# A change to a kernel

A Trainium2 kernel in raw Bass. Each change is traced through the code before it is run; then its result is given, and at the end why.

## The inputs

From the reference program:

~~~python
D_MODEL = 1024
BATCH = 1
SEQ = 1024
DEPTH = 1
DEC_BATCH = 8
DEC_SEQ = 1
PAST_LEN = 2048
PAGE_SIZE = 128
HEAD_DIM = 64
NSA_HEADS = 8
NSA_GROUPS = 2
HPG = NSA_HEADS // NSA_GROUPS
ROT_DIM = HEAD_DIM // 4
ROPE_THETA = 500000.0
CMP_BLK = 32
CMP_STRIDE = 16
CMP_HID = HEAD_DIM
SLC_BLK = 64
N_SEL = 16
WINDOW = 512
Q_BLK = 128
HG_HEADS = 4
HG_FDIM = 128
HG_IDIM = 128
HG_CHUNK = 64
D_FF = 2816
CONV_W = 3
EPS = 1e-6
NEG = -1e30
NSA_WIDTH = NSA_HEADS * HEAD_DIM
KV_WIDTH = NSA_GROUPS * HEAD_DIM
HG_FWIDTH = HG_HEADS * HG_FDIM
HG_IWIDTH = HG_HEADS * HG_IDIM
IN_SPLITS = (NSA_WIDTH, KV_WIDTH, KV_WIDTH, KV_WIDTH, KV_WIDTH, KV_WIDTH, KV_WIDTH, 3 * NSA_HEADS,
             HG_FWIDTH, HG_FWIDTH, HG_IWIDTH, HG_IWIDTH, D_MODEL, D_MODEL)
N_IN = sum(IN_SPLITS)
kernel_name = 'nsa_hgrn2_gated_hybrid_step'
~~~

The reference program's inputs, by name, type and shape:

~~~text
x_prompt: float32 [1, 1024, 1024]
x_sample: float32 [8, 1, 1024]
cache_cmp_k: float32 [1, 160, 128, 2, 64]
cache_cmp_v: float32 [1, 160, 128, 2, 64]
cache_slc_k: float32 [1, 160, 128, 2, 64]
cache_slc_v: float32 [1, 160, 128, 2, 64]
cache_win_k: float32 [1, 8, 512, 2, 64]
cache_win_v: float32 [1, 8, 512, 2, 64]
state_hgrn: float32 [1, 8, 4, 128, 128]
state_ffn_conv: float32 [1, 8, 2, 2816]
page_table: int32 [8, 16]
c_prompt: float32 [1, 1024]
c_sample: float32 [8, 1024]
ada_w: float32 [1, 1024, 6144]
ada_b: float32 [1, 6144]
norm_attn: float32 [1, 1024]
norm_ffn: float32 [1, 1024]
w_in: float32 [1, 1024, 5400]
q_gain: float32 [1, 64]
k_gain: float32 [1, 3, 64]
cmp_w1: float32 [1, 2, 2048, 64]
cmp_w2: float32 [1, 2, 64, 64]
cmp_pe: float32 [1, 2, 32, 64]
hg_lb: float32 [2, 512]
hg_norm: float32 [1, 128]
w_br_nsa: float32 [1, 512, 1024]
w_br_hg: float32 [1, 512, 1024]
w_out: float32 [1, 1024, 1024]
w_up: float32 [1, 1024, 5632]
conv_w: float32 [1, 3, 2816]
conv_b: float32 [1, 2816]
w_down: float32 [1, 2816, 1024]
~~~

## The kernel

This version passes the check below. Parts that the changes do not touch are left out, as marked.

~~~python
import math
import numpy as np
import concourse.bass as bass
import concourse.mybir as mybir
F32 = mybir.dt.float32
F32R = mybir.dt.float32r
BF16 = mybir.dt.bfloat16
I32 = mybir.dt.int32
U32 = mybir.dt.uint32
U8 = mybir.dt.uint8
ALU = mybir.AluOpType
ACT = mybir.ActivationFunctionType
AX = mybir.AxisListType
P = 128
D = 1024
KT = D // P
SEQ = 1024
NB = 8
TOK = SEQ + NB
TT = SEQ // P
CH = TOK // 3
HD = 64
NH = 8
NG = 2
HPG = NH // NG
# ... lines 26 to 37 left out
WIN = 512
HGH = 4
DFF = 2816
FT = DFF // P
EPS = 1e-6
X3 = 4128
NEG = -1e30
SCALE = HD ** -0.5
C_Q, C_KC, C_VS, C_GATE, C_HQ, C_HF, C_HI, C_HG, C_GA, C_GB = (
    0, 512, 896, 1280, 1304, 1816, 2328, 2840, 3352, 4376)
SH1, SC1, G1, SH2, SC2, G2 = (KT * i for i in range(6))
class Core:
    pass
class Unit:
    def __init__(self, kind, t, h, lo, n, last):
        self.kind, self.t, self.h, self.lo, self.n, self.last = kind, t, h, lo, n, last
def rows_of(t):
    return P if t < TT else NB
class Chain:
    def __init__(self, sem):
        self.sem, self.base, self.n, self.per = sem, 0, 0, None
    def link(self, eng, ins):
        self.n += 1
        ins.then_inc(self.sem, 1)
        eng.wait_ge(self.sem, self.base + self.n)
    def enter(self, i, per):
        self.before = self.base + self.n
# ... lines 65 to 71 left out
    add = np.zeros((P, 2, P), np.float32)
# ... lines 73 to 81 left out
    rope = np.concatenate([cos, cos, sin, sin], axis=1).astype(np.float32)
# ... lines 83 to 121 left out
    s.xT, s.xT_r = view(x, 0, KT, TOK), x_short(0, KT, TOK)
    s.h_raw, h_short = region("hT", KT * TOK)
    s.hT = h_short(0, KT, TOK)
    s.ring, s.ring_short = region("ring", 8192)
    s.work, s.work_short = region("work", 25904)
    s.ident = sb("ident", [P, P], F32)
    s.identb = sb("identb", [P, P], BF16)
    s.ones = sb("ones", [P, P], F32)
    s.add = sb("add", [P, 2, P], BF16)
    s.rope = sb("rope", [P, TT + 1, 32], F32)
    s.gain = sb("gain", [P, 4, HD], F32)
    s.vec = sb("vec", [P, 80], F32)
    s.conv = sb("conv", [P, 4, FT], F32)
    s.mod = sb("mod", [P, 6 * KT, NB + 1], F32)
    s.A1 = sb("A1", [P, KT, NB + 1], F32)
    s.A2 = sb("A2", [P, KT, NB + 1], F32)
    s.cT = sb("cT", [P, KT, NB + 1], F32)
    s.eps = sb("eps", [P, 1], F32)
    s.gidx = sb("gidx", [P, NB], U32)
    s.psall = nc.alloc_psum_tensor("psall", [P, 8 * 512], F32)
    s.ps = [s.psall[:, 512 * i:512 * (i + 1)] for i in range(8)]
    s.stage_sems = []
    def sem(name):
        s.stage_sems.append(nc.alloc_semaphore(name))
        return s.stage_sems[-1]
    s.sem = sem
    s.dve_chain = Chain(nc.alloc_semaphore("dve_chain"))
    s.act_chain = Chain(nc.alloc_semaphore("act_chain"))
# ... lines 150 to 161 left out
def wait(eng, sem, value):
    if not isinstance(value, int) or value > 0:
        eng.wait_ge(sem, value)
# ... lines 165 to 177 left out
def bc(ap, shape):
    return ap.to_broadcast(list(shape))
def high(eng, hi, src):
    return eng.tensor_copy(hi, src)
def low(eng, lo, src, hi):
    return eng.tensor_tensor(lo, src, hi, ALU.subtract)
def product(pe, out, w, x, first, last):
    pe.matmul(out, w[0], x[0], start=first, stop=False)
    pe.matmul(out, w[0], x[1], start=False, stop=False)
    return pe.matmul(out, w[1], x[0], start=False, stop=last)
class Norm:
    def __init__(self, s, name, A, shift, t, lo, sq, logs, rstd, part, banks):
        self.s, self.A, self.shift, self.t, self.lo = s, A, shift, t, lo
        self.sq, self.logs, self.rstd, self.part, self.banks = sq, logs, rstd, part, banks
        self.squared, self.summed, self.rstd_ready = (s.sem(f"{name}_{x}") for x in ("squared", "summed", "rstd"))
        self.scaled, self.hi_ready, self.ready = (s.sem(f"{name}_{x}") for x in ("scaled", "hi", "ready"))
# ... lines 194 to 196 left out
    def sum(self, pe, k):
        pe.wait_ge(self.squared, k + 1)
        for c in range(3):
            last = pe.matmul(self.s.ps[self.banks[c]][:, 0:CH], self.s.ones[:, :], self.sq[k % 2][:, c * CH:(c + 1) * CH],
                             start=(k == 0), stop=(k == KT - 1))
        last.then_inc(self.summed, 1)
    def root(self, act):
        s = self.s
        act.wait_ge(self.summed, KT)
        for c in range(3):
            last = act.activation(self.logs[:, c * CH:(c + 1) * CH], s.ps[self.banks[c]][:, 0:CH], ACT.Ln,
                                  bias=s.eps[:, 0:1], scale=1.0 / D)
        s.act_chain.link(act, last)
        act.activation(self.rstd, self.logs, ACT.Exp, scale=-0.5).then_inc(self.rstd_ready, 1)
        act.wait_ge(self.rstd_ready, 1)
    def take_high(self, act):
        s = self.s
        for k in range(KT):
            act.wait_ge(self.scaled, k + 1)
            act.activation(s.hT[:, k, 0:SEQ], self.t[:, k, 0:SEQ], ACT.Identity,
                           bias=s.mod[:, self.shift + k, 0:1]).then_inc(self.hi_ready, 1)
    def scale_and_take_low(self, v):
        s, ch, t = self.s, self.s.dve_chain, self.t
# ... lines 220 to 226 left out
        def take_low(k):
            v.wait_ge(self.hi_ready, k + 1)
            v.scalar_tensor_tensor(out=self.lo[:, k, 0:SEQ], in0=t[:, k, 0:SEQ], scalar=s.mod[:, self.shift + k, 0:1],
                                   in1=s.hT[:, k, 0:SEQ], op0=ALU.add, op1=ALU.subtract).then_inc(self.ready, 1)
        for k in range(KT):
            v.scalar_tensor_tensor(out=t[:, k, 0:SEQ], in0=s.xT[:, k, 0:SEQ], scalar=self.A[:, k, 0:1],
                                   in1=self.rstd[:, 0:SEQ], op0=ALU.mult, op1=ALU.mult).then_inc(self.scaled, 1)
# ... lines 234 to 401 stand in the diff
                                        bc(s.vec[:, first:end].unsqueeze(2), (P, n, 9)), ALU.add))
def scale_gain(s, v, A, scale, gain):
    ch = s.dve_chain
    ch.link(v, v.tensor_scalar(A[:, :, :], s.mod[:, scale:scale + KT, :], 1.0, None, ALU.add))
    ch.link(v, v.tensor_tensor(A[:, :, :], A[:, :, :], bc(s.vec[:, gain:gain + KT].unsqueeze(2), (P, KT, 9)), ALU.mult))
class TokenMajorWeights:
# ... lines 408 to 417 stand in the diff
        eng.dma_start(self.raw[g], self.w_in[:, :, c:c + w]).then_inc(self.loaded[g], 16)
# ... lines 419 to 433 stand in the diff
        self.s = s
        self.kx = [s.ring_short(7168, SEQ), s.work_short(24880, SEQ)]
        self.ka = [s.work_short(12384, SEQ), s.work_short(13416, SEQ)]
        self.rounded = [s.ring_short(6144, SEQ), s.work_short(6176, SEQ)]
        self.raw = [s.ksT, s.kwT]
# ... lines 439 to 471 left out
class CompressInputs:
    def __init__(self, s, T):
        self.s, self.T = s, T
        self.rows = [view(s.work, 2048 * a, CMP_STRIDE, P) for a in range(2)]
# ... lines 476 to 494 left out
    def index(self, v):
        ch = self.s.dve_chain
        v.wait_ge(self.paged, 32)
# ... lines 498 to 504 stand in the diff
    F = 21576
    sq = [view(s.work, F + 512 * i, 512) for i in range(2)]
    stat = [view(s.work, F + 1024 + 64 * i, 64) for i in range(2)]
    rot = [view(s.work, F + 1152 + 256 * i, 256) for i in range(2)]
# ... lines 509 to 515 stand in the diff
    copied = s.sem("t_copied")
    sent = [s.sem(f"t_sent{i}") for i in range(3)]
    sent_v = s.sem("t_sent_v")
# ... lines 519 to 526 stand in the diff
                weights.load(pool, g)
                weights.take_low(pool, g)
            pool.wait_ge(mm, 3 * NT)
            pool.wait_ge(turn_read, 3 * NT)
            splits.round_keys(pool, 1)
            pool.wait_ge(splits.k_round, 2)
            for part in range(2):
# ... lines 534 to 539 stand in the diff
                n = rows_of(t)
                st = qn[u % 3]
                sp.wait_ge(normed, u + 1)
# ... lines 543 to 576 left out
        def _(pe):
            def turn(u):
# ... lines 579 to 586 left out
                if g == 0:
                    for j in range(HPG):
                        last = pe.transpose(out[:, j * P:j * P + n], qn[u % 3][0:n, j * P:(j + 1) * P],
                                            s.ident[0:n, 0:n])
                else:
# ... lines 592 to 611 stand in the diff
                        if k == 0:
                            modulation.turn(pe, 3)
# ... lines 614 to 627 stand in the diff
            def evacuate(u):
                g, t = u // NT, u % NT
                n = rows_of(t)
                act.wait_ge(turned, u + 1)
                cols = slice(t * P, t * P + n)
                if g == 0:
                    src = view(s.ps[6 + u % 2], 0, HPG, P)[:, :, 0:n]
                    act.activation(s.qT[:, :, cols], src, ACT.Copy).then_inc(turn_read, 1)
# ... lines 636 to 641 stand in the diff
                norm.take_high(act, k)
            for u in range(UNITS):
# ... lines 644 to 646 left out
                act.wait_ge(mm, u + 1)
                if g == 3:
# ... lines 649 to 656 stand in the diff
                    if u == 3 * NT + 3:
                        act.wait_ge(copied, 3 * NT)
                        splits.keep_late(act)
                        splits.high_values(act, 0)
                    if u == 3 * NT + 5:
                        act.wait_ge(sent_v, 16 * (NT + WIN // P + 1))
                        splits.high_values(act, 1)
                    continue
                if u >= 2:
                    act.wait_ge(summed, u - 1)
                if g == 0:
                    act.activation(sq[u % 2][0:n, :], ps[0:n, :], ACT.Square).then_inc(squared, 1)
                elif g == 1:
                    if u >= NT + 3:
                        act.wait_ge(sent[u % 3], 16 * 3 * ((u - NT) // 3))
                    act.activation(qn[u % 3][0:n, P:2 * P], ps[0:n, P:2 * P], ACT.Copy)
                    act.activation(sq[u % 2][0:n, 0:384], ps[0:n, 0:384], ACT.Square).then_inc(squared, 1)
                else:
                    act.activation(s.vkv[0:n, t, :, :], ps[0:n, 0:512].rearrange("p (a c) -> p a c", a=2)[:, :, 0:P],
                                   ACT.Copy)
                    act.activation(s.gates[0:n, t, :], ps[0:n, 384:408], ACT.Exp, scale=-1.0)
                    act.activation(sq[u % 2][0:n, 0:P], ps[0:n, P:2 * P], ACT.Square).then_inc(squared, 1)
# ... lines 679 to 686 stand in the diff
                                            scale=1.0 / HD))
                act.activation(st[0:n, 16:24], st[0:n, 8:16], ACT.Exp, scale=-0.5).then_inc(rstd_ready, 1)
# ... lines 689 to 708 stand in the diff
                ps, st, sqt = s.ps[u % n_psum], stat[u % 2], sq[u % 2]
                if g == 0:
                    kinds, heads, gain, out = NG, HPG, 0, qn[u % 3]
                elif g == 1:
                    kinds, heads, gain, out = 2, NG, 1, qn[u % 3]
                else:
                    kinds, heads, gain, out = 1, NG, 3, qn[u % 3]
# ... lines 716 to 720 left out
                sums = st[0:n, 0:kinds * heads].rearrange("p (k h) -> p k h", k=kinds)
# ... lines 722 to 724 left out
                rstd = st[0:n, 16:16 + kinds * heads].rearrange("p (k h) -> p k h", k=kinds).unsqueeze(3)
# ... lines 726 to 754 left out
def stage_compress(nc, s, T, splits, inputs):
    R = 4096
    rows, w1, pe_rows, prompt_in = inputs.rows, inputs.w1, inputs.pe_rows, inputs.prompt_in
# ... lines 758 to 765 left out
    rows_in = [s.sem(f"c_rows{a}") for a in range(2)]
    turned, mixed, made = s.sem("c_turned"), s.sem("c_mixed"), s.sem("c_made")
    evac_a, evac_v = s.sem("c_evac_a"), s.sem("c_evac_v")
    lift, summed, gelu, placed = s.sem("c_lift"), s.sem("c_summed"), s.sem("c_gelu"), s.sem("c_placed")
# ... lines 770 to 794 left out
        def _(sp):
            for i in range(3):
                sp.dma_start(w2[0:HD, i, :], T["cmp_w2"][0, i // 2]).then_inc(w2_in, 16)
# ... lines 798 to 908 left out
def stage_prompt_attention(nc, s, T, splits):
    PROB = 6656
# ... lines 911 to 931 left out
    scored, maxed, exped, inverted, normed = (s.sem(f"a_{n}") for n in ("scored", "maxed", "exped", "inverted", "normed"))
    cmp_masked, cmp_inverted, cmp_normed = s.sem("a_cmp_masked"), s.sem("a_cmp_inverted"), s.sem("a_cmp_normed")
    turned, high_done, low_done, pv = s.sem("a_turned"), s.sem("a_high"), s.sem("a_low"), s.sem("a_pv")
    o_half, o_done, o_moved = s.sem("a_o_half"), s.sem("a_o_done"), [s.sem(f"a_o_moved_{e}") for e in "pav"]
    units, tiles, items = [], [], []
    at = 0
# ... lines 938 to 977 left out
    def of_items(name, after, before=None, picked=("cmp", "head")):
# ... lines 979 to 1002 left out
        def _(sp):
            sp.dma_start(cmp_add_f, T["c_cmp_add"]).then_inc(masks_in, 16)
            sp.dma_start(cmp_mul, T["c_cmp_mul"]).then_inc(masks_in, 16)
# ... lines 1006 to 1267 left out
    rows = view(s.work, X3, 2048)[0:ROWS]
# ... lines 1269 to 1291 left out
    turned, hi_done, lo_done, scored = (s.sem(f"d_{n}") for n in ("turned", "hi", "lo", "scored"))
# ... lines 1293 to 1582 left out
        self.raw = view(s.work, 9288, KT, P)
        self.hi, self.lo = s.work_short(8256, KT, P), s.work_short(9288, KT, P)
        self.loaded, self.cut, self.split = s.sem("h_loaded"), s.sem("h_cut"), s.sem("h_split")
        self.w_in = T["w_in"][0].rearrange("(k p) n -> p k n", p=P)
    def load(self, sp):
        sp.dma_start(self.raw, self.w_in[:, :, C_HF:C_HF + P]).then_inc(self.loaded, 16)
    def take_high(self, v):
        v.wait_ge(self.loaded, 16)
        high(v, self.hi, self.raw).then_inc(self.cut, 1)
    def take_low(self, v):
        v.wait_ge(self.cut, 1)
        low(v, self.lo, self.raw, self.hi).then_inc(self.split, 1)
# ... lines 1595 to 1597 left out
    raw = [view(s.ring, 2048 * i + 1024, KT, P) for i in range(2)]
# ... lines 1599 to 1603 left out
    S = view(s.ring, 7168, TT, P)
# ... lines 1605 to 1611 left out
    dec, dec_d, ssq, rstd, lnv = (st[:, 24 + 8 * i:32 + 8 * i] for i in range(5))
    od, sqd, lnd, rstd_d, part = (st[:, 64 + 8 * i:72 + 8 * i] for i in range(5))
    w_loaded = [s.sem(f"g_w{i}") for i in range(2)]
    cut, split = s.sem("g_cut"), s.sem("g_split")
    masks_in, lb_sub, lb_exp = s.sem("g_masks"), s.sem("g_lb_sub"), s.sem("g_lb_exp")
    projected, evac = s.sem("g_projected"), s.sem("g_evac")
# ... lines 1618 to 1663 left out
            def take_low(j):
                pool.wait_ge(cut, j)
                low(pool, w_lo[j % 2], raw[j % 2], w_hi[j % 2]).then_inc(split, 1)
# ... lines 1667 to 2043 left out
        self.raw = [view(t, at + 2048, 2, KT, P) for t, at in ((s.ring, 0), (s.work, 16512))]
        self.hi, self.lo = ([short(at + o, 2, KT, P) for short, at in ((s.ring_short, 0), (s.work_short, 16512))]
                            for o in (0, 2048))
        self.w_br = [view(t, at + 4096, 2, 4, P) for t, at in ((s.ring, 0), (s.work, 16512))]
        self.loaded = [s.sem(f"x_loaded{i}") for i in range(2)]
        self.cut, self.split = s.sem("x_cut"), s.sem("x_split")
# ... lines 2050 to 2058 left out
    def take_high(self, v, h, value):
        v.wait_ge(self.loaded[h], value)
        high(v, self.hi[h], self.raw[h]).then_inc(self.cut, 1)
    def take_low(self, pool, h):
        pool.wait_ge(self.cut, h + 1)
        low(pool, self.lo[h], self.raw[h], self.hi[h]).then_inc(self.split, 1)
    def load(self, sp, n, h):
        for branch, c in enumerate((C_GA, C_GB)):
            sp.dma_start(self.raw[h][:, branch], self.w_in[:, :, bass.ds(c + n * P, P)]).then_inc(self.loaded[h], 16)
def stage_mix(nc, s, T, gate_weights):
    ada = T["ada_w"].rearrange("(k p) n -> p k n", p=P)
    raw, w_hi, w_lo, loaded = gate_weights.raw, gate_weights.hi, gate_weights.lo, gate_weights.loaded
    w_br, cut, split = gate_weights.w_br, gate_weights.cut, gate_weights.split
# ... lines 2072 to 2082 left out
            def load(n, h):
                gate_weights.load(sp, n, h)
                gate_weights.load_branches(sp, n, h)
# ... lines 2086 to 2100 left out
        def _(pool):
            gate_weights.take_low(pool, 1)
            with pool.Fori(1, KT // 2) as i:
                for h in range(2):
                    pool.wait_ge(cut, 2 * i + h + 1)
                    low(pool, w_lo[h], raw[h], w_hi[h]).then_inc(split, 1)
# ... lines 2107 to 2183 left out
    raw = [view(s.ring, 2048 * i + 1024, KT, P) for i in range(2)]
# ... lines 2185 to 2187 left out
    x_in, cut, split = s.sem("w_x_in"), s.sem("w_cut"), s.sem("w_split")
# ... lines 2189 to 2193 left out
        def _(sp):
            for n in range(2):
                sp.dma_start(raw[n], w[:, :, n * P:(n + 1) * P]).then_inc(loaded[n], 16)
            sp.dma_start(s.xT[:, :, :], T["x_spill"]).then_inc(x_in, 16)
            for n in range(2, KT):
                sp.wait_ge(made, 3 * (n - 1))
                sp.dma_start(raw[n % 2], w[:, :, n * P:(n + 1) * P]).then_inc(loaded[n % 2], 16)
        @block.gpsimd
        def _(pool):
            for n in range(KT):
                if n == 1:
                    for k in range(2, KT, 3):
                        pool.wait_ge(mix_cut, k + 1)
                        low(pool, mix_lo[:, k, :], mix[:, k, :], mix_hi[:, k, :]).then_inc(mix_ready_p, 1)
                pool.wait_ge(cut, n + 1)
                low(pool, w_lo[n % 2], raw[n % 2], w_hi[n % 2]).then_inc(split, 1)
# ... lines 2210 to 2236 left out
        def _(act):
            for k in range(KT):
                act.activation(mix_hi[:, k, :], mix[:, k, :], ACT.Copy).then_inc(mix_cut, 1)
            for n in range(KT):
                act.wait_ge(added, 3 * n + 3)
                norm.square(act, n)
            norm.root(act)
# ... lines 2244 to 2273 left out
        self.raw = [view(s.ring, 4096 * f + 2048, 2, KT, P) for f in range(2)]
        self.split = [[s.ring_short(4096 * f + 2048 * i, 2, KT, P) for i in range(2)] for f in range(2)]
        self.rows = view(s.work, 19208, DFF)
        self.loaded, self.rows_in = [s.sem(f"f_up_in{i}") for i in range(2)], s.sem("f_rows_in")
        self.w_up = T["w_up"].rearrange("(k p) n -> p k n", p=P)
        self.state = T["state_ffn_conv"]
    def load(self, sp, f, h):
        for part in range(2):
            sp.dma_start(self.raw[h][:, part], self.w_up[:, :, bass.ds(part * DFF + f * P, P)]).then_inc(self.loaded[h], 16)
# ... lines 2283 to 2286 left out
def stage_ffn(nc, s, T, up_weights, norm):
    GR = FT // 2
    w_dn = T["w_down"].rearrange("(g e p) n -> p (g e) n", e=2, p=P)
    hi, lo = s.hT, s.work_short(0, KT, TOK)
# ... lines 2291 to 2297 left out
    rows = up_weights.rows
# ... lines 2299 to 2306 left out
    buf_out, turned, copied, out = s.sem("f_buf_out"), s.sem("f_turned"), s.sem("f_copied"), s.sem("f_out")
    u_read, v_read, silu_done, conv_a, conv_v = (s.sem(f"f_{n}") for n in ("u_read", "v_read", "silu", "conv_a", "conv_v"))
    conv = s.conv[:, :, :].rearrange("p j f -> p (j f)")
    x = s.xT
    def groups(eng, body, per=None, ch=None):
# ... lines 2312 to 2320 left out
    with nc.Block() as block:
# ... lines 2322 to 2450 left out
        def _(v):
# ... lines 2452 to 2493 left out
            def body(g, par, up, down, more=True):
# ... lines 2495 to 2510 left out
                if down:
                    for n in range(KT):
                        for c in range(3):
# ... lines 2514 to 2518 left out
                            at = x[:, n, c * CH:c * CH + m]
# ... lines 2520 to 2539 left out
def stage_output(nc, s, T):
    y = [view(s.ring, 1024 * i, D) for i in range(2)]
    turned, done = s.sem("o_turned"), [s.sem("o_done_v"), s.sem("o_done_a")]
    sent = [s.sem(f"o_sent{i}") for i in range(2)]
    with nc.Block() as block:
# ... lines 2545 to 2562 left out
        def _(v):
            copy_half(v, v.tensor_copy, 0)
        @block.scalar
        def _(act):
            copy_half(act, lambda o, i: act.activation(o, i, ACT.Copy), 1)
        @block.sync
        def _(sp):
            for t in range(TT + 1):
# ... lines 2571 to 2573 left out
                sp.dma_start(dst, y[t % 2][0:rows_of(t), :]).then_inc(sent[t % 2], 16)
            for b in range(2):
                sp.wait_ge(sent[b], 16 * len(range(b, TT + 1, 2)))
class FirstNorm:
    def __init__(self, s):
# ... lines 2579 to 2585 stand in the diff
            sp.dma_start(T["x_spill"][:, 2 * i:2 * i + 2, :], self.s.xT[:, 2 * i:2 * i + 2, :]).then_inc(self.spilled[i], 16)
    def scale(self, v, k):
        s, x = self.s, self.x[:, k, 0:SEQ]
        v.tensor_scalar(x, x, s.A1[:, k, 0:1], s.mod[:, SH1 + k, 0:1], ALU.mult, ALU.add).then_inc(self.scaled, 1)
# ... lines 2590 to 2600 stand in the diff
        ch.link(v, v.tensor_tensor(x, x, s.A1[:, :, 1:NB + 1], ALU.mult))
# ... lines 2602 to 2616 stand in the diff
        self.summed, self.moved, self.turned = s.sem("m_summed"), s.sem("m_moved"), s.sem("m_turned")
    def load(self, sp, p, h):
        ks, c = slice(4 * h, 4 * h + 4), self.chunk[p] * P
        sp.dma_start(self.panel[p][:, ks, :], self.ada[:, ks, c:c + 512]).then_inc(self.loaded[p][h], 16)
    def sum(self, pe, p, h):
        wait(pe, self.moved, p - 1)
        pe.wait_ge(self.loaded[p][h], 16)
        for k in range(4 * h, 4 * h + 4):
            last = pe.matmul(self.acc[p], self.s.cT[:, k, :], self.panel[p][:, k, :], start=(k == 0), stop=(k == KT - 1))
        if h:
            last.then_inc(self.summed, 1)
    def move(self, act, p):
        act.wait_ge(self.summed, p + 1)
        act.activation(self.rows[p][0:NB + 1, :], self.acc[p], ACT.Copy).then_inc(self.moved, 1)
    def turn(self, pe, p):
        pe.wait_ge(self.moved, p + 1)
        for i in range(4):
            last = pe.transpose(self.columns[p][:, 9 * i:9 * i + 9], self.rows[p][0:NB + 1, i * P:(i + 1) * P],
                                self.s.ident[0:NB + 1, 0:NB + 1])
        last.then_inc(self.turned, 1)
    def finish(self, v, p, panels):
        first = self.chunk[p]
        v.wait_ge(self.turned, p + panels)
        finish_modulation(self.s, v, first, first + 4 * panels, self.s.ps[(0, 0, 1, 5)[p]])
# ... lines 2641 to 2649 stand in the diff
    forget_weights = ForgetWeights(s, T)
    stage_decode_attention(nc, s, T, forget_weights)
    gate_weights = GateWeights(s, T)
    stage_hgrn(nc, s, T, forget_weights, gate_weights)
    stage_mix(nc, s, T, gate_weights)
    norm = Norm(s, "n2", s.A2, SH2, view(s.work, 0, KT, TOK), s.work_short(0, KT, TOK),
# ... lines 2656 to 2675 left out
    arrays, T = {}, {}
# ... lines 2677 to 2680 left out
        T[name] = nc.dram_tensor(f"in_{name}", a.shape, mybir.dt.from_np(a.dtype), kind="ExternalInput").ap()
    for name, shape in _OUTS:
        T[name] = nc.dram_tensor(f"out_{name}", shape, F32, kind="ExternalOutput").ap()
# ... lines 2684 to 2693 left out
~~~

## The check

Each version is built for the chip and then run in the instruction-level simulator with its race detector on. The run must end, and the outputs must be finite and agree with the reference within bounds. A version can fail by a data race, a semaphore race, a deadlock, NaN or inf, wrong values, a read of memory that it has not written, or a refusal by the build. The simulator fills memory that was never written with NaN and refuses most reads of bytes that still belong to an earlier tile.

## Change 1, to the kernel above

~~~diff
--- before.py
+++ after.py
@@ -234,168 +234,147 @@
             if k >= 1:
                 take_low(k - 1)
         take_low(KT - 1)
-def stage_modulation(nc, s, T, norm, projections, modulation):
+def first_programs(s, T, norm, projections, modulation):
     x_tm = view(s.work, 0, TT + 1, D)
     rows = view(s.work, 9216, P)
     crow = view(s.work, 9344, P)
     c_tm = view(s.work, 9472, D)
     add_f = view(s.work, 10496, 2, P)
     diag = view(s.work, 10752, TT + 1, P)
-    junk = view(s.work, 23720, D)
+    junk = s.psall[:, 0:D]
     sums, logs, rstd = (view(s.work, 24744 + 16 * i, TT + 1) for i in range(3))
     spread_ps, spread_dec = s.psall[:, 1024:2048], s.ps[4][:, 0:NB]
-    c_in, rows_in, s.late_in = s.sem("m_c_in"), s.sem("m_rows_in"), s.sem("m_late_in")
+    c_in, rows_in, late_in = s.sem("m_c_in"), s.sem("m_rows_in"), s.sem("m_late_in")
     x_in = [s.sem(f"m_x_in{i}") for i in range(4)]
     tr_done, ready = s.sem("m_tr_done"), s.sem("m_cT_ready")
-    evac_v, evac_a, squared = s.sem("m_evac_v"), s.sem("m_evac_a"), s.sem("m_squared")
-    ones_set, root, diag_ready, spread = (s.sem(f"m_{n}") for n in ("ones", "root", "diag", "spread"))
+    evac, squared = s.sem("m_evac"), s.sem("m_squared")
+    ones_set, root, diag_ready, spread, normed = (s.sem(f"m_{n}") for n in ("ones", "root", "diag", "spread", "normed"))
     NGRP = 2 * (TT + 1)
-    by_act = [g for g in range(NGRP) if g % 3 == 2]
-    by_dve = [g for g in range(NGRP) if g % 3 != 2]
-    def pair_of(t):
-        return min(t // 2, 3)
-    def evacuated(eng, g):
-        if g in by_act:
-            eng.wait_ge(evac_a, by_act.index(g) + 1)
-        else:
-            eng.wait_ge(evac_v, 3 + by_dve.index(g) + 1)
-    def evacuate_all(eng):
-        eng.wait_ge(evac_v, 3 + len(by_dve))
-        eng.wait_ge(evac_a, len(by_act))
-    with nc.Block() as block:
-        @block.sync
-        def _(sp):
-            sp.dma_start(s.ident[:, :], T["c_ident"]).then_inc(c_in, 16)
-            sp.dma_start(c_tm[0:1, :], T["c_prompt"]).then_inc(c_in, 16)
-            sp.dma_start(c_tm[1:NB + 1, :], T["c_sample"]).then_inc(c_in, 16)
-            modulation.load(sp, 0, 0)
-            modulation.load(sp, 0, 1)
-            for i in range(4):
-                sp.dma_start(x_tm[:, 2 * i:2 * i + 2, :],
-                             T["x_prompt"][0, 2 * i * P:(2 * i + 2) * P].rearrange("(t p) d -> p t d", p=P)).then_inc(x_in[i], 16)
-            sp.dma_start(x_tm[0:NB, TT, :], T["x_sample"].rearrange("b t d -> (b t) d")).then_inc(x_in[3], 16)
-            for p in (1, 2):
-                for h in range(2):
-                    modulation.load(sp, p, h)
-            sp.wait_ge(tr_done, 3 + NGRP)
-            sp.wait_ge(squared, TT + 1)
-            projections.load(sp, 0)
-            for h in range(2):
-                modulation.load(sp, 3, h)
-            evacuate_all(sp)
-            norm.spill(sp, T)
-        @block.gpsimd
-        def _(pool):
-            pool.dma_start(add_f, T["c_add"]).then_inc(s.late_in, 16)
-            pool.dma_start(s.rope[:, 0:TT, :], T["c_rope"][0:SEQ].rearrange("(t p) c -> p t c", p=P)).then_inc(s.late_in, 16)
-            pool.dma_start(s.rope[0:NB, TT, :], T["c_rope"][SEQ:TOK]).then_inc(s.late_in, 16)
-            pool.dma_start(s.gain[:, 0, :], T["q_gain"].partition_broadcast(P).rearrange("p a d -> p (a d)")).then_inc(s.late_in, 16)
-            pool.dma_start(s.gain[:, 1:4, :], T["k_gain"][0].partition_broadcast(P)).then_inc(s.late_in, 16)
-            projections.take_low(pool, 0)
-        @block.scalar
-        def _(act):
-            act.preload_act_table_set("natural_log_exp_and_others")
-            act.dma_start(rows[0:48, :], T["ada_b"][0].rearrange("(r p) -> r p", p=P)).then_inc(rows_in, 16)
-            act.dma_start(rows[48:56, :], T["norm_attn"][0].rearrange("(r p) -> r p", p=P)).then_inc(rows_in, 16)
-            act.dma_start(rows[56:64, :], T["norm_ffn"][0].rearrange("(r p) -> r p", p=P)).then_inc(rows_in, 16)
-            act.dma_start(rows[64:72, :], T["hg_lb"].rearrange("a (r p) -> (a r) p", p=P)).then_inc(rows_in, 16)
-            act.dma_start(rows[72:73, :], T["hg_norm"]).then_inc(rows_in, 16)
-            act.dma_start(crow[0:66, :], T["conv_w"][0].rearrange("j (r p) -> (j r) p", p=P)).then_inc(rows_in, 16)
-            act.dma_start(crow[66:88, :], T["conv_b"][0].rearrange("(r p) -> r p", p=P)).then_inc(rows_in, 16)
-            act.wait_ge(ones_set, 1)
-            for t in range(TT + 1):
-                n = rows_of(t)
-                act.wait_ge(x_in[pair_of(t)], 32 if pair_of(t) == 3 else 16)
-                s.act_chain.link(act, act.activation(junk[0:n, :], x_tm[0:n, t, :], ACT.Square, accum_out=sums[0:n, t:t + 1]))
-                act.nop().then_inc(squared, 1)
-                for g in (2 * t, 2 * t + 1):
-                    if g in by_act:
-                        half = g % 2
-                        act.wait_ge(tr_done, 4 + g)
-                        act.activation(s.xT[:, 4 * half:4 * half + 4, t * P:t * P + n],
-                                       view(s.ps[2 + g % 4], 0, 4, P)[:, :, 0:n], ACT.Copy).then_inc(evac_a, 1)
-                if t == 3:
-                    modulation.move(act, 0)
-            s.act_chain.link(act, act.activation(logs, sums, ACT.Ln, bias=s.eps[:, 0:1], scale=1.0 / D))
-            act.activation(rstd, logs, ACT.Exp, scale=-0.5).then_inc(root, 1)
-            modulation.move(act, 1)
-            projections.take_first_high(act, 0)
-            modulation.move(act, 2)
-            projections.take_first_high(act, 1)
-        @block.tensor
-        def _(pe):
-            pe.wait_ge(c_in, 48)
-            for k in range(KT):
-                last = pe.transpose(s.ps[1][:, 9 * k:9 * k + 9], c_tm[0:9, k * P:(k + 1) * P], s.ident[0:9, 0:9])
+    def wait_x(eng, t):
+        i = min(t // 2, 3)
+        eng.wait_ge(x_in[i], 32 if i == 3 else 16)
+    def sync(sp):
+        sp.dma_start(s.ident[:, :], T["c_ident"]).then_inc(c_in, 16)
+        sp.dma_start(c_tm[0:1, :], T["c_prompt"]).then_inc(c_in, 16)
+        sp.dma_start(c_tm[1:NB + 1, :], T["c_sample"]).then_inc(c_in, 16)
+        modulation.load(sp, 0, 0)
+        modulation.load(sp, 0, 1)
+        for i in range(4):
+            sp.dma_start(x_tm[:, 2 * i:2 * i + 2, :],
+                         T["x_prompt"][0, 2 * i * P:(2 * i + 2) * P].rearrange("(t p) d -> p t d", p=P)).then_inc(x_in[i], 16)
+        sp.dma_start(x_tm[0:NB, TT, :], T["x_sample"].rearrange("b t d -> (b t) d")).then_inc(x_in[3], 16)
+        modulation.load(sp, 1, 0)
+        modulation.load(sp, 1, 1)
+        projections.load(sp, 0)
+        for p in (2, 3):
+            modulation.load(sp, p, 0)
+            modulation.load(sp, p, 1)
+        sp.wait_ge(evac, 3 + NGRP)
+        norm.spill(sp, T)
+    def gpsimd(pool):
+        pool.dma_start(add_f, T["c_add"]).then_inc(late_in, 16)
+        pool.dma_start(s.rope[:, 0:TT, :], T["c_rope"][0:SEQ].rearrange("(t p) c -> p t c", p=P)).then_inc(late_in, 16)
+        pool.dma_start(s.rope[0:NB, TT, :], T["c_rope"][SEQ:TOK]).then_inc(late_in, 16)
+        pool.dma_start(s.gain[:, 0, :], T["q_gain"].partition_broadcast(P).rearrange("p a d -> p (a d)")).then_inc(late_in, 16)
+        pool.dma_start(s.gain[:, 1:4, :], T["k_gain"][0].partition_broadcast(P)).then_inc(late_in, 16)
+    def scalar(act):
+        act.preload_act_table_set("natural_log_exp_and_others")
+        act.dma_start(rows[0:48, :], T["ada_b"][0].rearrange("(r p) -> r p", p=P)).then_inc(rows_in, 16)
+        act.dma_start(rows[48:56, :], T["norm_attn"][0].rearrange("(r p) -> r p", p=P)).then_inc(rows_in, 16)
+        act.dma_start(rows[56:64, :], T["norm_ffn"][0].rearrange("(r p) -> r p", p=P)).then_inc(rows_in, 16)
+        act.dma_start(rows[64:72, :], T["hg_lb"].rearrange("a (r p) -> (a r) p", p=P)).then_inc(rows_in, 16)
+        act.dma_start(rows[72:73, :], T["hg_norm"]).then_inc(rows_in, 16)
+        act.dma_start(crow[0:66, :], T["conv_w"][0].rearrange("j (r p) -> (j r) p", p=P)).then_inc(rows_in, 16)
+        act.dma_start(crow[66:88, :], T["conv_b"][0].rearrange("(r p) -> r p", p=P)).then_inc(rows_in, 16)
+        act.wait_ge(ones_set, 1)
+        act.wait_ge(ready, 1)
+        for t in range(TT + 1):
+            n = rows_of(t)
+            wait_x(act, t)
+            s.act_chain.link(act, act.activation(junk[0:n, :], x_tm[0:n, t, :], ACT.Square, accum_out=sums[0:n, t:t + 1]))
+        act.nop().then_inc(squared, 1)
+        s.act_chain.link(act, act.activation(logs, sums, ACT.Ln, bias=s.eps[:, 0:1], scale=1.0 / D))
+        act.activation(rstd, logs, ACT.Exp, scale=-0.5).then_inc(root, 1)
+        modulation.move(act, 0)
+        act.wait_ge(tr_done, 3 + NGRP)
+        projections.take_first_high(act)
+        for p in (1, 2):
+            modulation.move(act, p)
+    def tensor(pe):
+        pe.wait_ge(c_in, 48)
+        for k in range(KT):
+            last = pe.transpose(s.ps[1][:, 9 * k:9 * k + 9], c_tm[0:9, k * P:(k + 1) * P], s.ident[0:9, 0:9])
+        last.then_inc(tr_done, 1)
+        pe.wait_ge(ready, 1)
+        for h in range(2):
+            modulation.sum(pe, 0, h)
+        pe.wait_ge(rows_in, 112)
+        pe.transpose(s.ps[2][:, 0:73], rows[0:73, :], s.ident[0:73, 0:73]).then_inc(tr_done, 1)
+        pe.transpose(s.ps[3][:, 0:88], crow[0:88, :], s.ident[0:88, 0:88]).then_inc(tr_done, 1)
+        for g in range(NGRP):
+            t, half = g // 2, g % 2
+            n = rows_of(t)
+            wait_x(pe, t)
+            pe.wait_ge(evac, 3 if g < 4 else 3 + g - 3)
+            for j in range(4):
+                k = 4 * half + j
+                last = pe.transpose(s.ps[2 + g % 4][:, j * P:j * P + n], x_tm[0:n, t, k * P:(k + 1) * P],
+                                    s.ident[0:n, 0:n])
             last.then_inc(tr_done, 1)
-            pe.wait_ge(ready, 1)
-            for h in range(2):
-                modulation.sum(pe, 0, h)
-            pe.wait_ge(rows_in, 112)
-            pe.transpose(s.ps[2][:, 0:73], rows[0:73, :], s.ident[0:73, 0:73]).then_inc(tr_done, 1)
-            pe.transpose(s.ps[3][:, 0:88], crow[0:88, :], s.ident[0:88, 0:88]).then_inc(tr_done, 1)
-            for g in range(NGRP):
-                t, half = g // 2, g % 2
-                n = rows_of(t)
-                pe.wait_ge(x_in[pair_of(t)], 32 if pair_of(t) == 3 else 16)
-                if g < 2:
-                    pe.wait_ge(evac_v, 3)
-                elif g >= 4:
-                    evacuated(pe, g - 4)
-                for j in range(4):
-                    k = 4 * half + j
-                    last = pe.transpose(s.ps[2 + g % 4][:, j * P:j * P + n], x_tm[0:n, t, k * P:(k + 1) * P],
-                                        s.ident[0:n, 0:n])
-                last.then_inc(tr_done, 1)
-            modulation.sum(pe, 1, 0)
-            evacuate_all(pe)
-            pe.wait_ge(diag_ready, 1)
-            for t in range(TT):
-                pe.matmul(spread_ps[:, t * P:(t + 1) * P], s.ones[:, :], diag[:, t, :], start=True, stop=True)
-            pe.matmul(spread_dec, s.ones[:, :], diag[:, TT, 0:NB], start=True, stop=True).then_inc(spread, 1)
-            modulation.sum(pe, 1, 1)
-            modulation.sum(pe, 2, 0)
-            modulation.turn(pe, 0)
-            modulation.turn(pe, 1)
-            modulation.sum(pe, 2, 1)
-            modulation.sum(pe, 3, 0)
-            modulation.turn(pe, 2)
-            modulation.sum(pe, 3, 1)
-        @block.vector
-        def _(v):
-            ch = s.dve_chain
-            v.memset(s.ones[:, :], 1.0)
-            v.memset(sums, 1.0)
-            v.memset(s.eps[:, :], EPS).then_inc(ones_set, 1)
-            v.wait_ge(tr_done, 1)
-            v.tensor_copy(s.cT[:, :, :], view(s.ps[1], 0, KT, 9)).then_inc(ready, 1)
-            v.wait_ge(c_in, 48)
-            v.tensor_copy(s.identb[:, :], s.ident[:, :])
-            v.wait_ge(tr_done, 3)
-            v.tensor_copy(s.vec[:, 0:73], s.ps[2][:, 0:73]).then_inc(evac_v, 1)
-            v.tensor_copy(s.conv[:, :, :], view(s.ps[3], 0, 4, FT)).then_inc(evac_v, 1)
-            v.wait_ge(evac_v, 2)
-            v.nop().then_inc(evac_v, 1)
-            for g in by_dve:
-                t, half = g // 2, g % 2
-                n = rows_of(t)
-                v.wait_ge(tr_done, 4 + g)
-                v.tensor_copy(s.xT[:, 4 * half:4 * half + 4, t * P:t * P + n],
-                              view(s.ps[2 + g % 4], 0, 4, P)[:, :, 0:n]).then_inc(evac_v, 1)
-            v.wait_ge(root, 1)
-            v.tensor_tensor(diag, bc(s.ident[:, :].unsqueeze(1), (P, TT + 1, P)), bc(rstd.unsqueeze(2), (P, TT + 1, P)),
-                            ALU.mult).then_inc(diag_ready, 1)
-            v.wait_ge(s.late_in, 80)
-            v.tensor_copy(s.add[:, :, :], add_f)
-            evacuate_all(v)
-            v.wait_ge(spread, 1)
-            for k in range(KT):
-                v.tensor_tensor(norm.x[:, k, 0:SEQ], s.xT[:, k, 0:SEQ], spread_ps, ALU.mult)
-            ch.link(v, v.tensor_tensor(norm.x[:, :, SEQ:TOK], s.xT[:, :, SEQ:TOK], bc(spread_dec.unsqueeze(1), (P, KT, NB)),
-                                       ALU.mult))
-            modulation.finish(v, 0, 2)
-            scale_gain(s, v, s.A1, SC1, 48)
-            modulation.finish(v, 2, 1)
+        for h in range(2):
+            modulation.sum(pe, 1, h)
+        pe.wait_ge(evac, 3 + NGRP)
+        pe.wait_ge(diag_ready, 1)
+        for t in range(TT):
+            pe.matmul(spread_ps[:, t * P:(t + 1) * P], s.ones[:, :], diag[:, t, :], start=True, stop=True)
+        pe.matmul(spread_dec, s.ones[:, :], diag[:, TT, 0:NB], start=True, stop=True).then_inc(spread, 1)
+        modulation.sum(pe, 2, 0)
+        pe.wait_ge(squared, 1)
+        modulation.turn(pe, 0)
+        modulation.turn(pe, 1)
+        modulation.sum(pe, 2, 1)
+        modulation.sum(pe, 3, 0)
+        modulation.turn(pe, 2)
+        modulation.sum(pe, 3, 1)
+    def vector(v):
+        ch = s.dve_chain
+        v.memset(s.ones[:, :], 1.0)
+        v.memset(sums, 1.0)
+        v.memset(s.eps[:, :], EPS).then_inc(ones_set, 1)
+        v.wait_ge(tr_done, 1)
+        v.tensor_copy(s.cT[:, :, :], view(s.ps[1], 0, KT, 9)).then_inc(ready, 1)
+        v.wait_ge(c_in, 48)
+        v.tensor_copy(s.identb[:, :], s.ident[:, :])
+        v.wait_ge(tr_done, 3)
+        v.tensor_copy(s.vec[:, 0:73], s.ps[2][:, 0:73]).then_inc(evac, 1)
+        v.tensor_copy(s.conv[:, :, :], view(s.ps[3], 0, 4, FT)).then_inc(evac, 1)
+        v.wait_ge(evac, 2)
+        v.nop().then_inc(evac, 1)
+        for g in range(NGRP):
+            t, half = g // 2, g % 2
+            n = rows_of(t)
+            v.wait_ge(tr_done, 4 + g)
+            v.tensor_copy(s.xT[:, 4 * half:4 * half + 4, t * P:t * P + n],
+                          view(s.ps[2 + g % 4], 0, 4, P)[:, :, 0:n]).then_inc(evac, 1)
+        v.wait_ge(root, 1)
+        v.tensor_tensor(diag, bc(s.ident[:, :].unsqueeze(1), (P, TT + 1, P)), bc(rstd.unsqueeze(2), (P, TT + 1, P)),
+                        ALU.mult).then_inc(diag_ready, 1)
+        v.wait_ge(late_in, 80)
+        v.tensor_copy(s.add[:, :, :], add_f)
+        v.tensor_scalar(s.gain[:, 0, :], s.gain[:, 0, :], SCALE, None, ALU.mult)
+        v.wait_ge(evac, 3 + NGRP)
+        v.wait_ge(spread, 1)
+        v.tensor_tensor(norm.x[:, :, SEQ:TOK], s.xT[:, :, SEQ:TOK], bc(spread_dec.unsqueeze(1), (P, KT, NB)), ALU.mult)
+        for k in range(KT):
+            v.tensor_tensor(norm.x[:, k, 0:SEQ], s.xT[:, k, 0:SEQ], spread_ps, ALU.mult).then_inc(normed, 1)
+        projections.take_first_low(v)
+        modulation.finish(v, 0, 2)
+        scale_gain(s, v, s.A1, SC1, 48)
+        modulation.finish(v, 2, 1)
+        v.wait_ge(normed, KT)
+    first = Core()
+    first.sync, first.gpsimd, first.scalar, first.tensor, first.vector = sync, gpsimd, scalar, tensor, vector
+    return first
 def finish_modulation(s, v, first, end, ps):
     n = end - first
     s.dve_chain.link(v, v.tensor_tensor(s.mod[:, first:end, :], view(ps, 0, n, 9),
@@ -408,10 +387,11 @@
     def __init__(self, s, T):
         self.groups = ((C_Q, 512), (C_KC, 384), (C_VS, 408), (C_HI, 512))
         home, short = (s.work, s.ring), (s.work_short, s.ring_short)
-        self.raw = [view(home[g % 2], 4096, KT, w) for g, (_, w) in enumerate(self.groups)]
+        self.raw = [view(home[g % 2], 4096 if g else 20640, KT, w) for g, (_, w) in enumerate(self.groups)]
         self.hi, self.lo = ([short[g % 2](at, KT, w) for g, (_, w) in enumerate(self.groups)] for at in (0, 4096))
         self.loaded = [s.sem(f"t_w{i}") for i in range(4)]
-        self.first_cut, self.cut, self.split = s.sem("t_first_cut"), s.sem("t_cut"), s.sem("t_split")
+        self.first_cut, self.first_split = s.sem("t_first_cut"), s.sem("t_first_split")
+        self.cut, self.split = s.sem("t_cut"), s.sem("t_split")
         self.w_in = T["w_in"][0].rearrange("(k p) n -> p k n", p=P)
     def load(self, eng, g):
         c, w = self.groups[g]
@@ -419,15 +399,14 @@
     def take_high(self, v, g):
         v.wait_ge(self.loaded[g], 16)
         high(v, self.hi[g], self.raw[g]).then_inc(self.cut, 1)
-    def take_first_high(self, act, half):
-        ks = slice(4 * half, 4 * half + 4)
+    def take_first_high(self, act):
         act.wait_ge(self.loaded[0], 16)
-        act.activation(self.hi[0][:, ks, :], self.raw[0][:, ks, :], ACT.Copy).then_inc(self.first_cut, 1)
+        act.activation(self.hi[0], self.raw[0], ACT.Copy).then_inc(self.first_cut, 1)
+    def take_first_low(self, v):
+        v.wait_ge(self.first_cut, 1)
+        low(v, self.lo[0], self.raw[0], self.hi[0]).then_inc(self.first_split, 1)
     def take_low(self, pool, g):
-        if g == 0:
-            pool.wait_ge(self.first_cut, 2)
-        else:
-            pool.wait_ge(self.cut, g)
+        pool.wait_ge(self.cut, g)
         low(pool, self.lo[g], self.raw[g], self.hi[g]).then_inc(self.split, 1)
 class Splits:
     def __init__(self, s):
@@ -498,7 +477,7 @@
         ch.link(v, v.tensor_copy(self.pages_f, self.pages.bitcast(I32)))
         ch.link(v, v.tensor_scalar(self.pages_f, self.pages_f, float(SUB_PER_PAGE), self.sub[:, 0:1], ALU.mult, ALU.add))
         v.tensor_copy(self.s.gidx[:, :], self.pages_f).then_inc(self.idx_ready, 1)
-def stage_token_major(nc, s, T, weights, norm, modulation, splits, inputs):
+def stage_token_major(nc, s, T, first, weights, norm, modulation, splits, inputs):
     groups, raw, w_hi, w_lo, w_loaded = weights.groups, weights.raw, weights.hi, weights.lo, weights.loaded
     cut, split = weights.cut, weights.split
     w_in = T["w_in"][0].rearrange("(k p) n -> p k n", p=P)
@@ -509,7 +488,7 @@
     qn = [view(s.work, F + 1664 + 512 * i, 512) for i in range(3)]
     NT = TT + 1
     UNITS = 4 * NT
-    n_psum, FIRST = 6, 3
+    n_psum, FIRST, LAG = 6, 3, 3
     mm, act_free, dve_free = s.sem("t_mm"), s.sem("t_act_free"), s.sem("t_dve_free")
     squared, summed, rstd_ready = s.sem("t_squared"), s.sem("t_summed"), s.sem("t_rstd")
     normed, turned, turn_read = s.sem("t_normed"), s.sem("t_turned"), s.sem("t_turn_read")
@@ -519,8 +498,7 @@
     with nc.Block() as block:
         @block.gpsimd
         def _(pool):
-            for k in range(1, KT, 2):
-                norm.take_low(pool, k, norm.ready_p)
+            first.gpsimd(pool)
             weights.take_low(pool, 1)
             for g in (2, 3):
                 pool.wait_ge(mm, (g - 1) * NT)
@@ -534,6 +512,8 @@
                 splits.low_values(pool, part)
         @block.sync
         def _(sp):
+            first.sync(sp)
+            sp.wait_ge(modulation.summed, 2)
             weights.load(sp, 1)
             for u in range(NT, 3 * NT):
                 g, t = u // NT, u % NT
@@ -592,20 +572,23 @@
                     at = 256 if g == 1 else 0
                     last = pe.transpose(out[:, 0:n], qn[u % 3][0:n, at:at + P], s.ident[0:n, 0:n])
                 last.then_inc(turned, 1)
+            first.tensor(pe)
             for u in range(UNITS):
                 g, t = u // NT, u % NT
                 n, w = rows_of(t), groups[g][1]
-                if t == 0:
-                    pe.wait_ge(split, g + 1)
+                if u == 0:
+                    pe.wait_ge(weights.first_split, 1)
+                elif t == 0:
+                    pe.wait_ge(split, g)
                 if u >= n_psum:
                     pe.wait_ge(act_free, u - n_psum + 1)
                     pe.wait_ge(dve_free, u - n_psum + 1)
                 if u == 0:
                     for k in range(KT):
-                        norm.wait_ready(pe, k)
-                        for first in range(FIRST):
-                            cols = slice(first * P, (first + 1) * P)
-                            last = product(pe, s.ps[first][:, 0:w], (s.hT[:, k, cols], s.xT_r[:, k, cols]),
+                        pe.wait_ge(norm.ready, k + 1)
+                        for b in range(FIRST):
+                            cols = slice(b * P, (b + 1) * P)
+                            last = product(pe, s.ps[b][:, 0:w], (s.hT[:, k, cols], s.xT_r[:, k, cols]),
                                            (w_hi[0][:, k, :], w_lo[0][:, k, :]), k == 0, k == KT - 1)
                             if k == KT - 1:
                                 last.then_inc(mm, 1)
@@ -614,14 +597,13 @@
                 if u == TT:
                     pe.wait_ge(norm.dec_ready, 1)
                 if u < FIRST:
-                    turn(u - 2)
                     continue
                 cols = slice(t * P, t * P + n)
                 for k in range(KT):
                     last = product(pe, s.ps[u % n_psum][0:n, 0:w], (s.hT[:, k, cols], s.xT_r[:, k, cols]),
                                    (w_hi[g][:, k, :], w_lo[g][:, k, :]), k == 0, k == KT - 1)
                 last.then_inc(mm, 1)
-                turn(u - 2)
+                turn(u - LAG)
         @block.scalar
         def _(act):
             ch = s.act_chain
@@ -636,6 +618,7 @@
                 else:
                     dst = s.ksT if g == 1 else s.kwT
                     act.activation(dst[:, cols], s.ps[6 + u % 2][:, 0:n], ACT.Copy).then_inc(turn_read, 1)
+            first.scalar(act)
             for k in range(KT):
                 if k == 4:
                     modulation.move(act, 3)
@@ -649,8 +632,8 @@
                     ch.link(act, act.activation(s.vhi[0:n, t, :], ps[0:n, :], ACT.Copy))
                     act.nop().then_inc(act_free, 1)
                     act.nop().then_inc(copied, 1)
-                    if u <= 3 * NT + 1:
-                        evacuate(u - 2)
+                    if u < 3 * NT + LAG:
+                        evacuate(u - LAG)
                     if u == 3 * NT + 2:
                         act.wait_ge(mm, 3 * NT)
                         splits.place_keys(act, 1, 0)
@@ -679,8 +662,8 @@
                 act.wait_ge(squared, u + 1)
                 act.nop().then_inc(act_free, 1)
                 act.nop().then_inc(copied, 1)
-                if u >= 2:
-                    evacuate(u - 2)
+                if u >= LAG:
+                    evacuate(u - LAG)
                 act.wait_ge(summed, u + 1)
                 st = stat[u % 2]
                 ch.link(act, act.activation(st[0:n, 8:16], st[0:n, 0:8], ACT.Ln, bias=s.eps[0:n, 0:1],
@@ -689,20 +672,20 @@
         @block.vector
         def _(v):
             ch = s.dve_chain
-            for i in range(2):
-                ch.link(v, v.memset(stat[i], 1.0))
-            ch.link(v, v.tensor_scalar(s.gain[:, 0, :], s.gain[:, 0, :], SCALE, None, ALU.mult))
+            first.vector(v)
             for k in range(KT):
                 if k == 4:
                     modulation.finish(v, 3, 1)
                 norm.scale(v, k)
                 if k % 2:
-                    norm.take_low(v, k - 1, norm.ready_v)
+                    norm.take_low(v, k - 1)
+                    norm.take_low(v, k)
             norm.decode_columns(v)
-            weights.take_high(v, 1)
+            for i in range(2):
+                ch.link(v, v.memset(stat[i], 1.0))
             for u in range(3 * NT):
-                if u in (NT + 6, 2 * NT + 6):
-                    v.wait_ge(mm, (u // NT) * NT)
+                if u % NT == 6:
+                    wait(v, mm, (u // NT) * NT)
                     weights.take_high(v, u // NT + 1)
                 g, t = u // NT, u % NT
                 n = rows_of(t)
@@ -2579,7 +2562,7 @@
         self.s = s
         self.x = view(s.work, 12384, KT, TOK)
         self.scaled, self.hi_ready, self.dec_ready = (s.sem(f"n1_{n}") for n in ("scaled", "hi", "dec"))
-        self.ready_v, self.ready_p = s.sem("n1_ready_v"), s.sem("n1_ready_p")
+        self.ready = s.sem("n1_ready")
         self.spilled = [s.sem(f"n1_spilled{i}") for i in range(KT // 2)]
     def spill(self, sp, T):
         for i in range(KT // 2):
@@ -2590,11 +2573,11 @@
     def take_high(self, act, k):
         act.wait_ge(self.scaled, k + 1)
         act.activation(self.s.hT[:, k, 0:SEQ], self.x[:, k, 0:SEQ], ACT.Copy).then_inc(self.hi_ready, 1)
-    def take_low(self, eng, k, ready):
-        eng.wait_ge(self.hi_ready, k + 1)
-        eng.wait_ge(self.spilled[k // 2], 16)
-        eng.tensor_tensor(self.s.xT_r[:, k, 0:SEQ], self.x[:, k, 0:SEQ], self.s.hT[:, k, 0:SEQ],
-                          ALU.subtract).then_inc(ready, 1)
+    def take_low(self, v, k):
+        v.wait_ge(self.hi_ready, k + 1)
+        v.wait_ge(self.spilled[k // 2], 16)
+        v.tensor_tensor(self.s.xT_r[:, k, 0:SEQ], self.x[:, k, 0:SEQ], self.s.hT[:, k, 0:SEQ],
+                        ALU.subtract).then_inc(self.ready, 1)
     def decode_columns(self, v):
         s, ch, dec = self.s, self.s.dve_chain, slice(SEQ, TOK)
         x = self.x[:, :, dec]
@@ -2602,15 +2585,13 @@
         ch.link(v, v.tensor_tensor(x, x, s.mod[:, SH1:SH1 + KT, 1:NB + 1], ALU.add))
         ch.link(v, high(v, s.hT[:, :, dec], x))
         low(v, s.xT_r[:, :, dec], x, s.hT[:, :, dec]).then_inc(self.dec_ready, 1)
-    def wait_ready(self, pe, k):
-        pe.wait_ge(self.ready_p if k % 2 else self.ready_v, k // 2 + 1)
 class Modulation:
     def __init__(self, s, T):
         self.s = s
         self.ada = T["ada_w"].rearrange("(k p) n -> p k n", p=P)
         self.chunk = (SC1, SC1 + 4, SH1, SH1 + 4)
         self.panel = [view(s.ring, 4096 * i, KT, 512) for i in range(2)] + [view(s.h_raw, 4096 * i, KT, 512) for i in range(2)]
-        self.rows = [view(s.work, 21672 + 512 * i, 512) for i in range(4)]
+        self.rows = [view(s.work, at, 512) for at in (9472, 9984, 8192, 8704)]
         self.acc = [s.ps[6 + p % 2][0:NB + 1, :] for p in range(4)]
         self.columns = [s.ps[0][:, 0:36], s.ps[0][:, 36:72], s.ps[1][:, 0:36], s.ps[5][:, 0:36]]
         self.loaded = [[s.sem(f"m_ada{p}{h}") for h in range(2)] for p in range(4)]
@@ -2641,9 +2622,9 @@
 def program(nc, T):
     s = allocate(nc)
     projections, modulation, norm = TokenMajorWeights(s, T), Modulation(s, T), FirstNorm(s)
-    stage_modulation(nc, s, T, norm, projections, modulation)
+    first = first_programs(s, T, norm, projections, modulation)
     splits, inputs = Splits(s), CompressInputs(s, T)
-    stage_token_major(nc, s, T, projections, norm, modulation, splits, inputs)
+    stage_token_major(nc, s, T, first, projections, norm, modulation, splits, inputs)
     stage_compress(nc, s, T, splits, inputs)
     stage_prompt_attention(nc, s, T, splits)
     recycle(nc, s)
~~~

### Trace

1. The diff, hunk by hunk.
   - `stage_modulation` becomes `first_programs`: five functions with no Block of their own. `junk` moves to PSUM banks 0-1. `evac_v`/`evac_a` become one `evac`, done wholly by VectorE. `squared` is raised once, `normed` is new, and the load order and waits change.
   - `TokenMajorWeights`: `raw[0]` goes to work 20640. `take_first_high` is one activation, and `take_first_low` on VectorE raises `first_split`.
   - `stage_token_major`: calls `first.*`, adds `LAG = 3`, makes `split` one lower, and gates SP on `modulation.summed`.
   - ScalarE and TensorE: `turn(u - 2)`/`evacuate(u - 2)` become `u - LAG`.
   - VectorE: the stat memsets come after `decode_columns`, and `take_high(v, 1)` moves to u = 6.
   - `FirstNorm`: one `ready`. `Modulation.rows` go to 9472, 9984, 8192, 8704.
   - `program`: passes `first`.

2. Bytes in work, in words. `x_tm` is 0-9216, rows 9216-9344, crow 9344-9472, `c_tm` 9472-10496, `add_f` 10496-10752, `diag` 10752-11904, `norm.x` 12384-20640, and `raw[0]` 20640-24736. `sums` starts at 24744. Among these first-stage buffers `raw[0]` is disjoint, so `projections.load(sp, 0)` without a wait overwrites none of them.

3. `raw[0]` does overlap sq (21576-22600), stat (22600-22728), rot and qn (23240-24776). Could stat be set while raw is still needed? The memsets follow `take_first_low`, which waited `first_cut` 1, so ScalarE's read is over, and VectorE's own read is covered by the waits of the linked operations in `scale_gain`, which stand between the two. The first `sq` write needs `mm` 1, which needs `first_split` 1. Closed.

4. `hi[0]` covers words 0-2048 and `lo[0]` 4096-6144, both inside `x_tm`. ScalarE waits `tr_done` 21 (3 + 18) and has linked all nine squares. VectorE waits `first_cut`. Closed for both.

5. `Modulation.rows`. Rows 0 and 1 lie on `c_tm`, read by the transposes before `tr_done` 1. ScalarE passed `ready` 1, which follows that. Rows 2 and 3 lie on `x_tm` tile 8, and `move(2)` comes after `tr_done` 21 on the same queue. Closed.

6. PSUM. `junk` covers banks 0-1. Bank 1 held the cT columns, and `act.wait_ge(ready, 1)` follows their copy. `turn(0)` into bank 0 follows `pe.wait_ge(squared, 1)`, raised after a linked square. Transposes use banks 2-5 with `pe.wait_ge(evac, 3 if g < 4 else 3 + g - 3)`. Trips: g = 0 waits 3. g = 4 needs group 0 out, which is 3 + 1 = 4, and waits 4. g = 17 waits 17, which is group 13 out. The spread matmuls wait 21. No collision.

7. The modulation chain, tested for a cycle. PE: sums 0 and 1, spread (needs `root`), `sum(2,0)` needs `moved` 1, `turn(1)` needs `moved` 2, `sum(2,1)` makes `summed` 3, `turn(2)` needs `moved` 3, then `sum(3,1)`. ScalarE: root, `move(0)`, first high, `move(1)`, `move(2)`. Each move needs only an earlier sum. VectorE k = 4 needs `turned` 4, issued after PE's k = 0 products. That turn needs `moved` 4, which ScalarE reaches at its own k = 4 after `scaled` 4. No cycle.

8. Panels and ring. `sp.wait_ge(modulation.summed, 2)` precedes the `raw[1]` load over panel 1. ScalarE writes hT over panel 2 after `move(2)`, so after `summed` 3, and words 4096-4124 over panel 3 at k = 7, after `move(3)`. Both are ordered.

9. Weight counts. `take_high` runs at u = 6, 15, 24 with `mm` waits of 0, 9, 18, for g = 1, 2, 3. `cut` reaches 1, 2, 3 and PE waits `split` g. At u = 9 PE needs `split` 1, which needs VectorE at u = 6. That trip waits on nothing later than unit 6, and PE has already issued units up to 8 and `turn(5)`. Consistent.

10. `xT_r` writes. VectorE now does both parities: k = 2 touches xT tile 1, covered by `spilled[0]`, which k = 0 already waited for. SP spills after `evac` 21. VectorE's reads of xT end at `normed` 8. Closed.

11. The lag. `qn` has three slots, `qn[u % 3]`. PE now issues `turn(u - 3)` after the matmuls of u. Those matmuls carry `last.then_inc(mm, 1)`, so `mm` can reach u + 1 before that turn has run. Does any engine write slot u % 3 on the strength of `mm` alone?
   - VectorE's wait before writing qn is in lines left out, so nothing is claimed there.
   - ScalarE writes it for g = 1: `act.activation(qn[u % 3][0:n, P:2 * P], ps[0:n, P:2 * P], ACT.Copy)`. Its guard is `if u >= NT + 3`, a wait on `sent`, so u = 9, 10, 11 have none.

12. Trip u = 9. The slot is 0. Unit 6 used slot 0, and being g = 0 its turn reads `qn[u % 3][0:n, j * P:(j + 1) * P]` for j = 0..3. With j = 1 that is columns 128-256, exactly the columns ScalarE writes.
   - Before the change, ScalarE's trip u = 8 ended with `evacuate(6)`, whose `act.wait_ge(turned, u + 1)` is `turned` 7. Unit 6 was turned before ScalarE reached u = 9.
   - After it, trip 8 does `evacuate(5)`, which proves only `turned` 6. `evacuate(6)` now stands in trip 9, after the qn copy. PE issues `turn(6)` after the matmuls of unit 9.

13. Might another wait at u = 9 close it? ScalarE waits `mm` 10, raised before `turn(6)`. It also waits `summed` 8, raised by VectorE for units up to 7. VectorE's slot reuse at unit 7 concerns slot 1, last used by unit 4, so even a slot-reuse wait there would say nothing of `turn(6)`. The `evacuate(5)` wait is `turned` 6. None requires `turned` 7. Lines 644-646 sit ahead of the `mm` wait and are not shown, but they are unchanged. A `turned` 7 wait there, before `mm` 10, would have been redundant in the passing code.

14. So PE's transpose of unit 6 reads columns 128-256 of slot 0 while ScalarE may write unit 9's keys there. The Trainium skill's overview says engines run in parallel and synchronize only through semaphores, and none links these two. u = 10 (slot 1, unit 7) repeats it, as does u = 11 (slot 2, unit 8) on rows 0-8. From u = 12 the earlier unit has g = 1, whose turn reads from column 256, and `sent` guards the outgoing rows.

15. Does the longer lag deadlock first? ScalarE trip u needs `turned` u - 2, which PE issues after `mm` u + 1. That turn needs unit u - 3 normalised, which VectorE can already do. No cycle appears. The tail `if u < 3 * NT + LAG` evacuates units 24, 25, 26 at u = 27, 28, 29, so none is missed.

16. Weighing. Startup, the PSUM banks and the merged stage close by explicit waits. The one fault is ScalarE's copy into `qn` at u = 9..11, which depended on `evacuate(u - 3)` having run one trip earlier. Nothing orders the pair on any schedule, so the race detector should report it first at unit 9. The forecast is a data race.

Verdict before the run: it fails with a data race (chance of passing: 5 in 100).

### Result

The version failed with a data race.

~~~text
RaceCondition: Single-core race (core 0)
WRITE(work) without proper synchronization with prior op READ(work) which is PE instruction #405, but this WRITE is only synchronized with PE instructions through #403.
Prior Instruction I-720 :  PE Matmult out=[dt.float32@psall_set+3200:[[4096, 128], [1, 128]]] in=[dt.float32@ident_set:[[128, 128], [1, 128]], dt.float32@work_set+23368:[[25904, 128], [1, 128]]] start_tensor_calc=True stop_tensor_calc=True is_transpose=True tile_size=(128, 128) tile_position=(0, 0) 
Current Instruction I-1639 : ACT Activation wait:S[t_summed]>=8 out=[dt.float32@work_set+23368:[[25904, 128], [1, 128]]] in=[dt.float32@psall_set+1664:[[4096, 128], [1, 128]], 0, 1, 0] func=ActivationFunctionType.Copy 
~~~

## Trying a fix

Steps 11 to 14 found this fault: READ #405 is a `turn(6)` transpose from work 23368 (23240 + 128, slot 0), and the WRITE is unit 9's copy, ordered only through #403. Units 9 to 11 need `turned` u - 2 before that copy.

~~~diff
--- before.py
+++ after.py
@@ -653,4 +653,6 @@
                     if u >= NT + 3:
                         act.wait_ge(sent[u % 3], 16 * 3 * ((u - NT) // 3))
+                    else:
+                        act.wait_ge(turned, u - 2)
                     act.activation(qn[u % 3][0:n, P:2 * P], ps[0:n, P:2 * P], ACT.Copy)
                     act.activation(sq[u % 2][0:n, 0:384], ps[0:n, 0:384], ACT.Square).then_inc(squared, 1)
~~~

Units 9, 10 and 11 wait for `turned` 7, 8 and 9, so `turn(u - 3)` has ended before slot u % 3 is written. PE issues that turn after unit u's matmuls, and it needs only earlier units' normalisation and evacuation, so no cycle appears. VectorE's own `qn` writes follow `rstd_ready`, which follows `evacuate(u - 3)`. The remaining risk is a second fault hidden behind this one in left-out lines; it looks small. Chance of passing: 87 in 100.

The patched version passed the check.

The run confirms that the race is gone and that the added waits cause no deadlock; the patched version was not run on a chip. It cures the fault and keeps the lag of three, giving up the freedom of units 9 to 11 to copy and square before `turn(u - 3)` ends. The literal `u - 2` is not tied to `LAG`. The forecast guessed at left-out lines for VectorE's `rstd_ready` wait and the needs of `turn`.

## Why change 1 failed

Engines run in parallel and only semaphores order them, as the Trainium skill's architecture overview states. Before the change, `evacuate(u - 2)` in the previous trip waited for the turn of the slot's last unit, so the copy needed no wait of its own. A chip is exposed too: unit 6's query transpose could pick up the columns that ScalarE copies for unit 9 (not run).

The trace in hindsight. The forecast of a data race was right, by the real cause. Steps 11 to 14 decided it.

Steps 4, 8 and 10 assume two-byte elements for the `short` views, whose definition is left out: "words 0-2048", "4096-4124 ... at k = 7", "k = 2 touches xT tile 1". Printed bounds fit four bytes better: `ring_short(7168, SEQ)` ends at 8192 and `work_short(24880, SEQ)` at 25904. `hi[0]` would then cover 0-4096, and panel 3 would first be touched at k = 3 (3096-4120), before `move(3)`. That is still ordered, because `turned` 3 follows `sum(3,0)`.

Step 14 calls the overwriting data "unit 9's keys", which the printed code does not support. ScalarE copies columns 128-256 with a plain `ACT.Copy`, while the columns turned into `ksT` start at 256; by the layout from `C_KC` to `C_VS` the middle columns are more likely values. The race is the same either way.

Step 12 says that trip 8 ended with `evacuate(6)`. The call stands before that trip's `act.wait_ge(summed, u + 1)` and its two activations, and it still precedes the copy of unit 9.

Step 13 leaned on left-out lines 644-646; the message settles that they did not protect. It also counts only `summed` 8, though trip 8 had already waited for `summed` 9; the message shows that this did not order the copy after `turn(6)` either. The patched version's run settles the deadlock doubt of step 15.

To carry over. When a consumer is delayed by one more trip over a ring of buffers, recheck every engine that writes a slot: with lag equal to the slot count, a wait placed after the write no longer protects the slot's previous reader.
